# A change to a kernel

A Trainium2 kernel in Tile. Each change is traced through the code before it is run; then its result is given, and at the end why.

## The reference

~~~python
import math
import jax, jax.numpy as jnp
from jax import lax
import numpy as np
D_MODEL = 1024
BATCH = 1
SEQ = 512
DEPTH = 1
PLE_DIM = 256
CONV_CH = 512
CONV_WIDTH = 31
ATTN_HEADS = 4
ATTN_HD = 64
ATTN_VD = 2 * ATTN_HD
ATTN_QK = ATTN_HEADS * 2 * ATTN_HD
ATTN_W = ATTN_HEADS * ATTN_VD
POOL_CH = 512
POOL_WINDOWS = (2, 4, 8, 16)
POOL_GROUPS = 4
POOL_GC = POOL_CH // POOL_GROUPS
N_BRANCH = 3
D_FF = 4 * D_MODEL
REL_BUCKETS = 32
REL_MAX_DIST = 128
Q_BLOCK = 128
EPS = 1e-6
IN_SPLITS = (CONV_CH, CONV_CH, ATTN_QK, ATTN_QK, ATTN_W, POOL_CH, N_BRANCH * D_MODEL)
D_IN = CONV_CH * 2 + ATTN_QK * 2 + ATTN_W + POOL_CH + N_BRANCH * D_MODEL
kernel_name = "hybrid_gated_conv_diffattn_pool_block"
def rmsnorm(x, g):
    xf = x.astype(jnp.float32)
    y = xf * lax.rsqrt(jnp.mean(xf * xf, axis=-1, keepdims=True) + EPS) * g
    return y.astype(x.dtype)
def layernorm(x, g, b):
    xf = x.astype(jnp.float32)
    mu = jnp.mean(xf, axis=-1, keepdims=True)
    xc = xf - mu
    var = jnp.mean(xc * xc, axis=-1, keepdims=True)
    return (xc * lax.rsqrt(var + EPS) * g + b).astype(x.dtype)
def split_cols(t):
    out, off = [], 0
    for w in IN_SPLITS:
        out.append(t[..., off:off + w])
        off += w
    return out
def rel_bucket(dist):
    n = jnp.maximum(dist, 0)
    max_exact = REL_BUCKETS // 2
    nf = jnp.maximum(n, 1).astype(jnp.float32)
    large = max_exact + (jnp.log(nf / max_exact) / math.log(REL_MAX_DIST / max_exact)
                         * (REL_BUCKETS - max_exact)).astype(jnp.int32)
    large = jnp.minimum(large, REL_BUCKETS - 1)
    return jnp.where(n < max_exact, n, large)
def conv_module(a, b, w_dw, b_dw, ln_g, ln_b, w_pw):
    u = a * jax.nn.sigmoid(b)
    u = lax.conv_general_dilated(u, w_dw, window_strides=(1,),
                                 padding=[(CONV_WIDTH - 1, 0)],
                                 dimension_numbers=("NWC", "WIO", "NWC"),
                                 feature_group_count=CONV_CH) + b_dw
    u = jax.nn.silu(layernorm(u, ln_g, ln_b))
    return u @ w_pw
def diff_attention(q, k, v, rel_bias, lam_p, subln_g, lambda_init):
    B, S = q.shape[0], q.shape[1]
    lp = lam_p.astype(jnp.float32)
    lam = jnp.exp(jnp.sum(lp[0] * lp[1])) - jnp.exp(jnp.sum(lp[2] * lp[3])) + lambda_init
    q = q * (ATTN_HD ** -0.5)
    outs = []
    for start in range(0, S, Q_BLOCK):
        end = start + Q_BLOCK
        qb, kb, vb = q[:, start:end], k[:, :end], v[:, :end]
        logits = jnp.einsum("bqhmd,bkhmd->bhmqk", qb, kb).astype(jnp.float32)
        dist = jnp.arange(start, end)[:, None] - jnp.arange(end)[None, :]
        bias = rel_bias[rel_bucket(dist)].astype(jnp.float32)
        bias = jnp.transpose(bias, (2, 0, 1))[None, :, None]
        logits = jnp.where(dist >= 0, logits + bias, -1e30)
        probs = jax.nn.softmax(logits, axis=-1)
        attn = probs[:, :, 0] - lam * probs[:, :, 1]
        outs.append(jnp.einsum("bhqk,bkhe->bqhe", attn.astype(vb.dtype), vb))
    o = jnp.concatenate(outs, axis=1)
    o = rmsnorm(o, subln_g) * (1.0 - lambda_init)
    return o.reshape(B, S, ATTN_W)
def pool_mixer(u, w_group, scale, w_proj):
    B, S, _ = u.shape
    uf = u.astype(jnp.float32).reshape(B, S, POOL_GROUPS, POOL_GC)
    c = jnp.pad(jnp.cumsum(uf, axis=1), ((0, 0), (1, 0), (0, 0), (0, 0)))
    t = jnp.arange(S)
    groups = []
    for g, w in enumerate(POOL_WINDOWS):
        lo = jnp.maximum(t + 1 - w, 0)
        cnt = jnp.minimum(t + 1, w).astype(jnp.float32)[None, :, None]
        mean = (c[:, 1:, g] - c[:, lo, g]) / cnt
        groups.append(mean - uf[:, :, g])
    pooled = jnp.stack(groups, axis=2)
    y = jnp.einsum("bsgc,gcd->bsgd", pooled, w_group.astype(jnp.float32))
    y = (y.reshape(B, S, POOL_CH) * scale).astype(u.dtype)
    return y @ w_proj
def setup_inputs(seed: int = 0) -> dict:
    key = jax.random.key(seed)
    ks = jax.random.split(key, 32)
    f32 = jnp.float32
    def nrm(k, shape, fan_in):
        return jax.random.normal(k, shape, f32) * (fan_in ** -0.5)
    def gain(k, shape):
        return 1.0 + 0.05 * jax.random.normal(k, shape, f32)
    def small(k, shape):
        return 0.02 * jax.random.normal(k, shape, f32)
    L = DEPTH
    return {
        "x": jax.random.normal(ks[0], (BATCH, SEQ, D_MODEL), f32),
        "p": jax.random.normal(ks[1], (DEPTH, BATCH, SEQ, PLE_DIM), f32),
        "rel_bias": 0.5 * jax.random.normal(ks[2], (REL_BUCKETS, ATTN_HEADS), f32),
        "g_pre_mix": gain(ks[3], (L, D_MODEL)),
        "w_in": nrm(ks[4], (L, D_MODEL, D_IN), D_MODEL),
        "conv_dw_w": nrm(ks[5], (L, CONV_WIDTH, 1, CONV_CH), CONV_WIDTH),
        "conv_dw_b": small(ks[6], (L, CONV_CH)),
        "conv_ln_g": gain(ks[7], (L, CONV_CH)),
        "conv_ln_b": small(ks[8], (L, CONV_CH)),
        "w_conv_out": nrm(ks[9], (L, CONV_CH, D_MODEL), CONV_CH),
        "lam_p": 0.1 * jax.random.normal(ks[10], (L, 4, ATTN_HD), f32),
        "subln_g": gain(ks[11], (L, ATTN_VD)),
        "w_attn_out": nrm(ks[12], (L, ATTN_W, D_MODEL), ATTN_W),
        "pool_w": nrm(ks[13], (L, POOL_GROUPS, POOL_GC, POOL_GC), POOL_GC),
        "pool_scale": gain(ks[14], (L, POOL_CH)),
        "w_pool_out": nrm(ks[15], (L, POOL_CH, D_MODEL), POOL_CH),
        "w_out": nrm(ks[16], (L, D_MODEL, D_MODEL), D_MODEL),
        "g_post_mix": gain(ks[17], (L, D_MODEL)),
        "g_pre_mlp": gain(ks[18], (L, D_MODEL)),
        "w_mlp_in": nrm(ks[19], (L, D_MODEL, D_FF), D_MODEL),
        "w_mlp_out": nrm(ks[20], (L, D_FF, D_MODEL), D_FF),
        "g_post_mlp": gain(ks[21], (L, D_MODEL)),
        "w_ple_proj": nrm(ks[22], (L, PLE_DIM, D_MODEL), PLE_DIM),
        "w_ple_gate": nrm(ks[23], (L, D_MODEL, D_MODEL), D_MODEL),
    }
def reference(x, p, rel_bias, g_pre_mix, w_in, conv_dw_w, conv_dw_b, conv_ln_g, conv_ln_b,
              w_conv_out, lam_p, subln_g, w_attn_out, pool_w, pool_scale, w_pool_out,
              w_out, g_post_mix, g_pre_mlp, w_mlp_in, w_mlp_out, g_post_mlp,
              w_ple_proj, w_ple_gate):
    B, S, D = x.shape
    for i in range(DEPTH):
        lambda_init = 0.8 - 0.6 * math.exp(-0.3 * i)
        h = rmsnorm(x, g_pre_mix[i])
        ca, cb, q, k, v, pu, gl = split_cols(h @ w_in[i])
        y_conv = conv_module(ca, cb, conv_dw_w[i], conv_dw_b[i], conv_ln_g[i], conv_ln_b[i],
                             w_conv_out[i])
        o = diff_attention(q.reshape(B, S, ATTN_HEADS, 2, ATTN_HD),
                           k.reshape(B, S, ATTN_HEADS, 2, ATTN_HD),
                           v.reshape(B, S, ATTN_HEADS, ATTN_VD),
                           rel_bias, lam_p[i], subln_g[i], lambda_init)
        y_attn = o @ w_attn_out[i]
        y_pool = pool_mixer(pu, pool_w[i], pool_scale[i], w_pool_out[i])
        gates = jax.nn.sigmoid(gl).reshape(B, S, N_BRANCH, D)
        merged = gates[:, :, 0] * y_conv + gates[:, :, 1] * y_attn + gates[:, :, 2] * y_pool
        x = x + rmsnorm(merged @ w_out[i], g_post_mix[i])
        h = rmsnorm(x, g_pre_mlp[i])
        f = jnp.square(jax.nn.relu(h @ w_mlp_in[i])) @ w_mlp_out[i]
        x = x + rmsnorm(f, g_post_mlp[i])
        x = x + jax.nn.sigmoid(x @ w_ple_gate[i]) * (p[i] @ w_ple_proj[i])
    return x
_drawn_inputs = setup_inputs
def setup_inputs(seed=0):
    import zlib
    import numpy as np
    out = dict(_drawn_inputs(seed))
    spreads = {}
    factors = {'conv_dw_b': 3.995, 'conv_ln_g': 2.897, 'conv_ln_b': 8.0}
    for name, (base, spread) in spreads.items():
        noise = np.random.default_rng([zlib.crc32(name.encode()), seed]).standard_normal(out[name].shape)
        drawn = base * np.exp(spread * noise) if base else spread * noise
        out[name] = __import__('jax').numpy.asarray(drawn.astype(out[name].dtype))
    for name, factor in factors.items():
        out[name] = (out[name] * factor).astype(out[name].dtype)
    return out
~~~

## The kernel

This version passes the check below. Parts that the changes do not touch are left out, as marked.

~~~python
import math
from contextlib import ExitStack
import concourse.bass as bass
import concourse.tile as tile
from concourse import mybir
from concourse.masks import make_identity
from concourse._compat import with_exitstack
F32 = mybir.dt.float32
F32R = mybir.dt.float32r
AF = mybir.ActivationFunctionType
ALU = mybir.AluOpType
P = 128
S = 512
HALF = 256
D = 1024
KT = 8
DFF = 4096
NH = 4
CW = 31
WINDOWS = (2, 4, 8, 16)
# ... lines 21 to 27 stand in the diff
LN_G, LN_B, POOL_S = DW_B + 4, DW_B + 8, DW_B + 12
SUBLN = DW_B + 16
LAM = SUBLN + 1
CINV = LAM + 256
NPAR = CINV + 64
# ... lines 33 to 60 stand in the diff
    nc = tc.nc
    cp = ctx.enter_context(tc.tile_pool(name="cp", bufs=1))
    rawp = ctx.enter_context(tc.tile_pool(name="rawp", bufs=2))
# ... lines 64 to 73 stand in the diff
        uid[0] += 1
        return (pool or ap).tile([P, n], dt, tag=tag, name=f"{name}_{uid[0]}")
    def bank(tag="mm"):
        uid[0] += 1
        return ps.tile([P, S], F32, tag=tag, name=f"{tag}_{uid[0]}")
    def small(n, name):
        uid[0] += 1
        return sp.tile([P, n], F32, tag=f"{name}{n}", name=f"{name}_{uid[0]}", bufs=8)
    def mul_split(h, l, src, scale=1.0):
        nc.scalar.activation(out=h, in_=src, func=AF.Copy, scale=scale)
        nc.vector.scalar_tensor_tensor(out=l, in0=src, scalar=scale, in1=h.bitcast(F32),
                                       op0=ALU.mult, op1=ALU.subtract)
    def mm3(o, sh, sl, mh, ml, first, last):
        nc.tensor.matmul(out=o, lhsT=sh, rhs=mh, start=first, stop=False)
# ... lines 88 to 103 stand in the diff
    nc.sync.dma_start(out=oh_sb, in_=onehot)
    ident = cp.tile([P, P], F32, name="ident")
    make_identity(nc, ident)
    ones_col = cp.tile([P, 1], F32, name="ones_col")
    nc.vector.memset(ones_col, 1.0)
    mean_mat = cp.tile([P, P], F32, name="mean_mat")
    nc.vector.memset(mean_mat, 1.0 / S)
    neghalf = cp.tile([P, 4], F32, name="neghalf")
    nc.vector.memset(neghalf, -0.5)
    def pcol(c, n=1):
        return par_sb[:, c:c + n]
    def rstd_from(ssq, inv_n, n, name):
        c = small(n, name + "c")
        nc.vector.tensor_scalar(out=c, in0=ssq, scalar1=inv_n, scalar2=EPS, op0=ALU.mult, op1=ALU.add)
        r = small(n, name + "r")
        nc.gpsimd.tensor_tensor(out=r, in0=c, in1=neghalf[:, 0:n], op=ALU.pow)
        return r
    def rstd_pe(sq, lo, n, inv_n, rB, tag="at"):
        with tc.high_priority(offset=400):
            rstd_pe_(sq, lo, n, inv_n, rB, tag)
    def rstd_pe_(sq, lo, n, inv_n, rB, tag):
        b = bank(tag)
        for j in range(n):
            nc.tensor.matmul(out=b[:, j:j + 1], lhsT=sq[:, lo + j * P:lo + (j + 1) * P], rhs=ones_col,
                             start=True, stop=True)
        r = rstd_from(b[:, 0:n], inv_n, n, "pe")
        b2 = bank(tag)
        for j in range(n):
            nc.tensor.matmul(out=b2[:, j * P:(j + 1) * P], lhsT=r[:, j:j + 1].to_broadcast([P, P]),
                             rhs=ident, start=True, stop=True)
        nc.scalar.copy(out=rB[:, lo:lo + n * P], in_=b2[:, 0:n * P])
    scratch = {}
    def rstd_dma(sq, inv_n, name, tag="at"):
        with tc.high_priority(offset=400):
            return rstd_dma_(sq, inv_n, name, tag)
    def rstd_dma_(sq, inv_n, name, tag):
        b = bank(tag)
        nc.tensor.matmul(out=b[0:1, :], lhsT=ones_col, rhs=sq, start=True, stop=True)
        row = act_tile("row")[0:1, :]
        nc.scalar.copy(out=row, in_=b[0:1, :])
        d1 = dr.tile([1, S], F32, name=f"d1_{name}")
        d2 = dr.tile([P, 4], F32, name=f"d2_{name}")
        nc.gpsimd.dma_start(out=d1, in_=row)
        c4 = small(4, "c4")
        nc.gpsimd.dma_start(out=c4, in_=bass.AP(tensor=d1.tensor, offset=d1.offset, ap=[[4, P], [1, 4]]))
        r = rstd_from(c4, inv_n, 4, "dm")
        nc.gpsimd.dma_start(out=d2, in_=r)
        rB = act_tile("rB")
# ... lines 152 to 204 stand in the diff
        mul_split(h, l, x_t[kt], pcol(G_PRE_MIX + kt))
        xn.append((h, l))
    lam_t = cp.tile([P, 8], F32, name="lam_t")
    lam_s = cp.tile([P, 2, 64], F32, name="lam_s")
    for i in range(2):
        a0 = LAM + 128 * i
        nc.vector.tensor_tensor(out=lam_s[:, i, :], in0=pcol(a0, 64), in1=pcol(a0 + 64, 64), op=ALU.mult)
        nc.vector.reduce_sum(out=lam_t[:, i:i + 1], in_=lam_s[:, i, :], axis=mybir.AxisListType.X)
    nc.scalar.activation(out=lam_t[:, 2:4], in_=lam_t[:, 0:2], func=AF.Exp)
    nc.vector.tensor_tensor(out=lam_t[:, 4:5], in0=lam_t[:, 3:4], in1=lam_t[:, 2:3], op=ALU.subtract)
    nc.vector.tensor_scalar(out=lam_t[:, 5:6], in0=lam_t[:, 4:5], scalar1=-LAMBDA_INIT, scalar2=None, op0=ALU.add)
    neg_lam = lam_t[:, 5:6]
    sub_g = cp.tile([P, 1], F32, name="sub_g")
    nc.vector.tensor_scalar(out=sub_g, in0=pcol(SUBLN), scalar1=1.0 - LAMBDA_INIT, scalar2=None, op0=ALU.mult)
    rel_r = rawp.tile([NH, 640], F32, tag="raw", name="rel_r")
    nc.vector.memset(rel_r, NEG)
    b = bank("at")
    nc.tensor.matmul(out=b[0:NH, :], lhsT=rb_sb, rhs=oh_sb, start=True, stop=True)
    nc.scalar.copy(out=rel_r[:, 0:S], in_=b[0:NH, :])
    rel_d = dr.tile([NH, 640], F32, name="rel_d")
# ... lines 225 to 237 stand in the diff
        for b, sc in zip(bs, (ATT_SCALE, 1.0)):
            h, l = act_tile("qkh", F32R), act_tile("qkl", F32R)
            mul_split(h, l, b, sc)
            res.append((h, l))
        return res
    ATT_SCALE = 0.125
    v_hl = []
    o_hl = [None] * NH
    def load_bias(h):
        t = act_tile("bias")
        src = rep_d[h]
# ... lines 249 to 261 stand in the diff
            for ph in range(3):
                for m in range(2):
                    lhs = (qh, qh, ql)[ph][64 * m:64 * m + 64, qb * P:(qb + 1) * P]
# ... lines 265 to 283 stand in the diff
            nc.vector.tensor_tensor(out=c1, in0=rc[:, 1:2], in1=neg_lam, op=ALU.mult)
# ... lines 285 to 321 stand in the diff
    def evac_glu(bs):
        u = act_tile("u", n=S + CW - 1)
        nc.gpsimd.memset(u[:, 0:CW - 1], 0.0)
        sg = act_tile("sg")
        nc.scalar.activation(out=sg, in_=bs[1], func=AF.Sigmoid)
        nc.vector.tensor_tensor(out=u[:, CW - 1:], in0=bs[0], in1=sg, op=ALU.mult)
        return u
    def conv(ct, u):
        acc = act_tile("acc")
        w0 = DW_W + ct * CW
        nc.scalar.activation(out=acc, in_=u[:, 0:S], func=AF.Identity, scale=pcol(w0), bias=pcol(DW_B + ct))
        for k in range(1, CW):
            nc.vector.scalar_tensor_tensor(out=acc, in0=u[:, k:k + S], scalar=pcol(w0 + k), in1=acc,
                                           op0=ALU.mult, op1=ALU.add)
            yield 0.67
        c_acc[ct] = acc
    def conv_norm():
        def total(ts, name):
            t = act_tile(name)
            nc.vector.tensor_tensor(out=t, in0=ts[0], in1=ts[1], op=ALU.add)
            for z in ts[2:]:
                nc.vector.tensor_tensor(out=t, in0=t, in1=z, op=ALU.add)
            return t
        mu = bank("at")
        nc.tensor.matmul(out=mu, lhsT=mean_mat, rhs=total(c_acc, "csum"), start=True, stop=True)
        yield 1.8
        sqs = []
        for ct in range(4):
            nc.vector.tensor_tensor(out=c_acc[ct], in0=c_acc[ct], in1=mu, op=ALU.subtract)
            q = act_tile("csq")
            nc.scalar.activation(out=q, in_=c_acc[ct], func=AF.Square)
# ... lines 353 to 359 stand in the diff
            sg = act_tile("csg")
            nc.scalar.activation(out=sg, in_=a, func=AF.Sigmoid, scale=pcol(LN_G + ct), bias=pcol(LN_B + ct))
            nc.scalar.activation(out=a, in_=a, func=AF.Identity, scale=pcol(LN_G + ct), bias=pcol(LN_B + ct))
            nc.vector.tensor_tensor(out=a, in0=a, in1=sg, op=ALU.mult)
            hl = act_tile("ch", F32R), act_tile("cl", F32R)
            mul_split(*hl, a)
            c_hl[ct] = hl
            yield 1.9
    PADW = 16
    y_hl = [None] * 4
    pw_hl = []
    def evac_pool(bs):
        us = []
        for b in bs:
            u = act_tile("pu", n=PADW + S)
            nc.gpsimd.memset(u[:, 0:PADW], 0.0)
            nc.scalar.copy(out=u[:, PADW:], in_=b)
            us.append(u)
        return us
    def pool_group(g, u):
        w = WINDOWS[g]
        cur, step = u, 1
        while step < w:
            nxt = act_tile("win", n=PADW + S)
            lo = 2 * step - 1
            nc.vector.tensor_tensor(out=nxt[:, lo:], in0=cur[:, lo:], in1=cur[:, lo - step:PADW + S - step], op=ALU.add)
            cur, step = nxt, 2 * step
            yield 0.62
        d = act_tile("pd")
        nc.vector.scalar_tensor_tensor(out=d, in0=cur[:, PADW:], scalar=1.0 / w, in1=u[:, PADW:],
                                       op0=ALU.mult, op1=ALU.subtract)
        e = small(16, "pe")
        nc.vector.tensor_tensor(out=e[:, 0:w], in0=cur[:, PADW:PADW + w], in1=pcol(CINV + 16 * g, w), op=ALU.mult)
        nc.vector.tensor_tensor(out=d[:, 0:w], in0=e[:, 0:w], in1=u[:, PADW:PADW + w], op=ALU.subtract)
        h, l = act_tile("pdh", F32R), act_tile("pdl", F32R)
        mul_split(h, l, d)
        yield 1.6
        b = bank("at")
        wh, wl = pw_hl[0]
        mm3(b, wh[:, g * P:(g + 1) * P], wl[:, g * P:(g + 1) * P], h, l, True, True)
        hl = act_tile("yh", F32R), act_tile("yl", F32R)
# ... lines 401 to 448 stand in the diff
        return g
    ywt = [None]
    def y_mm(m, src):
        if m % 2 == 0:
            ywt[0] = next_chunk()
        wh, wl = ywt[0]
        b = bank()
        for kt in range(4):
            c0 = ((m % 2) * 4 + kt) * P
            mm3(b, wh[:, c0:c0 + P], wl[:, c0:c0 + P], *src[kt], kt == 0, kt == 3)
        return b
    def add_branch(m, g, b):
        with tc.high_priority(offset=300):
            if merged[m] is None:
                merged[m] = act_tile("merged")
                nc.vector.tensor_tensor(out=merged[m], in0=b, in1=g, op=ALU.mult)
            else:
# ... lines 466 to 494 stand in the diff
        hl = act_tile("mgh", F32R), act_tile("mgl", F32R)
        mul_split(*hl, merged[m])
        mg.append(hl)
    x_t = []
    for kt in range(KT):
        t = act_tile("x")
        nc.sync.dma_start(out=t, in_=xT[:, kt, :])
        x_t.append(t)
    HALVES = (slice(0, HALF), slice(HALF, S))
    def split_output(src, group, evac, done):
        cs = [next_chunk() for _ in range(4)]
        bs = [bank() for _ in range(4)]
        for kt in range(KT):
            for (wh, wl), b in zip(cs, bs):
                mm3(b, wh[:, kt * P:(kt + 1) * P], wl[:, kt * P:(kt + 1) * P], *src[kt], kt == 0, kt == KT - 1)
        for m in range(4):
            evac(m, bs[m], slice(0, S))
        cs = [next_chunk() for _ in range(4)]
        bs = [bank() for _ in range(4)]
        for hf in range(2):
            sl = HALVES[hf]
            for m in range(4):
                wh, wl = cs[m]
                for kt in range(KT):
                    mm3(bs[m][:, sl], wh[:, kt * P:(kt + 1) * P], wl[:, kt * P:(kt + 1) * P],
                        src[kt][0][:, sl], src[kt][1][:, sl], kt == 0, kt == KT - 1)
                evac(m + 4, bs[m], sl)
            done(hf)
    mix = [act_tile("mix") for _ in range(KT)]
    msum = act_tile("msum")
    def sum_squares(total, src, first, sl):
        if first:
            nc.scalar.activation(out=total[:, sl], in_=src, func=AF.Square)
        else:
            q = act_tile("sq")
            nc.scalar.activation(out=q[:, sl], in_=src, func=AF.Square)
            nc.vector.tensor_tensor(out=total[:, sl], in0=total[:, sl], in1=q[:, sl], op=ALU.add)
    def evac_mix(m, b, sl):
        sum_squares(msum, b[:, sl], m == 0, sl)
        nc.scalar.copy(out=mix[m][:, sl], in_=b[:, sl])
    xg = [(act_tile("xgh", F32R, "xn", xnp), act_tile("xgl", F32R, "xn", xnp)) for _ in range(KT)]
    mB = act_tile("mB")
    x1sum = act_tile("x1sum")
    def residual_half(hf, src, ssum, rB, gcol, xs):
        sl = HALVES[hf]
        rstd_pe(ssum, hf * HALF, 2, 1.0 / D, rB)
        for m in range(KT):
            nc.vector.scalar_tensor_tensor(out=src[m][:, sl], in0=src[m][:, sl], scalar=pcol(gcol + m),
                                           in1=rB[:, sl], op0=ALU.mult, op1=ALU.mult)
            nc.vector.tensor_tensor(out=xs[m][:, sl], in0=xs[m][:, sl], in1=src[m][:, sl], op=ALU.add)
            yield m, sl
    def mix_done(hf):
        for m, sl in residual_half(hf, mix, msum, mB, G_POST_MIX, x_t):
            mul_split(xg[m][0][:, sl], xg[m][1][:, sl], x_t[m][:, sl], pcol(G_PRE_MLP + m))
        for m in range(KT):
            sl = HALVES[hf]
            sum_squares(x1sum, x_t[m][:, sl], m == 0, sl)
    split_output(mg, None, evac_mix, mix_done)
    def side_by_side_halves(src):
        cs = [next_chunk() for _ in range(4)]
        bs = [bank() for _ in range(4)]
        for sl in HALVES:
            for kt in range(KT):
                for (wh, wl), b in zip(cs, bs):
                    mm3(b[:, sl], wh[:, kt * P:(kt + 1) * P], wl[:, kt * P:(kt + 1) * P],
                        src[kt][0][:, sl], src[kt][1][:, sl], kt == 0, kt == KT - 1)
        return bs
    def one_tile(src, tag="mm"):
        wh, wl = next_chunk()
        b = bank(tag)
        for kt in range(KT):
            mm3(b, wh[:, kt * P:(kt + 1) * P], wl[:, kt * P:(kt + 1) * P], *src[kt], kt == 0, kt == KT - 1)
        return b
    f = [act_tile("f") for _ in range(KT)]
# ... lines 569 to 571 left out
    def hidden(b):
        t = act_tile("t")
        nc.vector.scalar_tensor_tensor(out=t, in0=b, scalar=0.0, in1=rB2[0], op0=ALU.max, op1=ALU.mult)
        nc.scalar.activation(out=t, in_=t, func=AF.Square)
        hl = act_tile("sh", F32R), act_tile("sl", F32R)
        mul_split(*hl, t)
        return hl
    x2 = []
    def evac_f(m, b, sl):
        nc.vector.tensor_tensor(out=f[m][:, sl], in0=f[m][:, sl], in1=b[:, sl], op=ALU.add)
        sum_squares(fsum, f[m][:, sl], m == 0, sl)
    def f_done(hf):
        if not x2:
            x2.extend((act_tile("x2h", F32R, "xn", xnp), act_tile("x2l", F32R, "xn", xnp)) for _ in range(KT))
        for m, sl in residual_half(hf, f, fsum, fB, G_POST_MLP, x_t):
            mul_split(x2[m][0][:, sl], x2[m][1][:, sl], x_t[m][:, sl])
    for quarter in range(4):
        s_hl = []
        if quarter == 0:
            bs = side_by_side_halves(xg)
            rB2[0] = rstd_dma(x1sum, 1.0 / D, "x1")
            s_hl = [hidden(b) for b in bs]
            s_hl += [hidden(one_tile(xg, "at" if i < 2 else "mm")) for i in range(4)]
        else:
            s_hl = [hidden(one_tile(xg)) for _ in range(8)]
        if quarter < 3:
            for m in range(KT):
                b = one_tile(s_hl)
                if quarter == 0:
                    nc.scalar.copy(out=f[m], in_=b)
# ... lines 602 to 605 left out
    proj = []
    for m in range(KT):
        t = act_tile("proj2")
        nc.sync.dma_start(out=t, in_=proj_d[m])
        proj.append(t)
    def finish(m, b, sl):
        g = act_tile("pg")
        nc.scalar.activation(out=g[:, sl], in_=b[:, sl], func=AF.Sigmoid)
        nc.vector.tensor_tensor(out=g[:, sl], in0=g[:, sl], in1=proj[m][:, sl], op=ALU.mult)
        nc.vector.tensor_tensor(out=g[:, sl], in0=g[:, sl], in1=x_t[m][:, sl], op=ALU.add)
        nc.sync.dma_start(out=out[:, m, sl], in_=g[:, sl])
    for m, b in enumerate(side_by_side_halves(x2)):
        finish(m, b, slice(0, S))
    for m in range(4, KT):
        b = one_tile(x2, "at")
        finish(m, b, slice(0, S))
# ... lines 622 to 628 left out
def _layout(inp):
    import numpy as np
    g = {k: np.asarray(v) for k, v in inp.items()}
    f = np.float32
    def feat(a, n):
        return np.ascontiguousarray(a.T.reshape(n, P, S).transpose(1, 0, 2))
    def tiles(w):
        k, m = w.shape
        return w.reshape(k // P, P, m // P, P).transpose(2, 1, 0, 3)
    w_in = g["w_in"][0]
    cols = lambda a, n: w_in[:, a:a + n]
    m_tiles = lambda w: [t.reshape(P, -1) for t in tiles(w)]
    conv_a, conv_b = m_tiles(cols(0, 512)), m_tiles(cols(512, 512))
    q, k = m_tiles(cols(1024, 512)), m_tiles(cols(1536, 512))
    pool = m_tiles(cols(2560, 512))
    gates = m_tiles(cols(3072, 3072))
    v = cols(2048, 512).reshape(KT, P, 512).transpose(1, 0, 2)
    def pairs(w, n):
        t = tiles(w)
        return [t[i:i + n].transpose(1, 0, 2, 3).reshape(P, -1) for i in range(0, len(t), n)]
    ch = pairs(g["w_ple_proj"][0], 4)
    ch += [q[0], k[0]] + [v[:, 2 * i:2 * i + 2].reshape(P, -1) for i in range(4)]
    for i in range(4):
        ch += [conv_a[i], conv_b[i]]
        if i < 3:
            ch += [q[i + 1], k[i + 1]]
    ch += pool
    pw = np.zeros((P, 1024), f)
    pw[:, :512] = g["pool_w"][0].transpose(1, 0, 2).reshape(P, 512)
    ch += [pw]
    for br, w in ((2, "w_pool_out"), (1, "w_attn_out")):
        y = pairs(g[w][0], 2)
        for i in range(4):
            ch += gates[br * 8 + 2 * i:br * 8 + 2 * i + 2] + [y[i]]
    ch += gates[0:8] + pairs(g["w_conv_out"][0], 2)
    ch += m_tiles(g["w_out"][0])
    w1 = m_tiles(g["w_mlp_in"][0])
    for i in range(4):
        ch += w1[8 * i:8 * i + 8] + m_tiles(g["w_mlp_out"][0][1024 * i:1024 * i + 1024])
    ch += m_tiles(g["w_ple_gate"][0])
    if len(ch) % 2:
        ch.append(np.zeros((P, 1024), f))
    wts = np.ascontiguousarray(np.stack(ch).reshape(-1, 2, P, 1024).transpose(0, 2, 1, 3).reshape(-1, P, 2048))
    par = np.zeros((P, NPAR), f)
    vec = lambda a: a.reshape(-1, P).T
# ... lines 674 to 677 left out
    par[:, DW_W:DW_W + 4 * CW] = dw.reshape(CW, 4, P).transpose(2, 1, 0).reshape(P, -1)
# ... lines 679 to 681 left out
    par[:, LAM:LAM + 256] = g["lam_p"][0].reshape(1, 256)
    for i, w in enumerate(WINDOWS):
        par[:, CINV + 16 * i:CINV + 16 * i + 16] = (f(1.0) / np.minimum(np.arange(16) + 1, w).astype(f))[None]
    onehot = np.zeros((32, S), f)
    onehot[_rel_bucket(S - 1 - np.arange(S)), np.arange(S)] = 1.0
    return [feat(g["x"][0], KT), feat(g["p"][0, 0], 2), wts, par, np.ascontiguousarray(g["rel_bias"]), onehot]
_INS = ["xT", "pT", "wts", "par", "rel_bias", "onehot"]
_OUTS = [((P, KT, S), "float32")]
def kernel(**inputs):
# ... lines 691 to 697 left out
    for name, a in zip(_INS, _layout(inputs)):
        arrays[f"in_{name}_dram"] = a
        args.append(nc.dram_tensor(f"in_{name}_dram", a.shape, _mybir.dt.from_np(a.dtype), kind="ExternalInput").ap())
    for i, (shape, dtype) in enumerate(_OUTS):
        dt = _mybir.dt.from_np(_np.dtype(dtype))
        args.append(nc.dram_tensor(f"out_{i}_dram", shape, dt, kind="ExternalOutput").ap())
# ... lines 704 to 707 left out
    return _np.ascontiguousarray(got.transpose(2, 1, 0).reshape(1, S, D))
~~~

## The check

Each version is built for the chip and then run in the instruction-level simulator with its race detector on. The run must end, and the outputs must be finite and agree with the reference within bounds. A version can fail by a data race, a semaphore race, a deadlock, NaN or inf, wrong values, a read of memory that it has not written, or a refusal by the build. The simulator fills memory that was never written with NaN and refuses most reads of bytes that still belong to an earlier tile. Tile gives a tile its slot at its first write; tiles of one tag take their slots in the order in which the code first writes them, while other ready work may be reordered; a deadlock over slots is found when the kernel is built.

## Change 1, to the kernel above

~~~diff
--- before.py
+++ after.py
@@ -21,7 +21,6 @@
 EPS = 1e-6
 NEG = -1e30
 LAMBDA_INIT = 0.8 - 0.6 * math.exp(-0.3 * 0)
-AHEAD = 4
 G_PRE_MIX, G_POST_MIX, G_PRE_MLP, G_POST_MLP = 0, 8, 16, 24
 DW_W = 32
 DW_B = DW_W + 4 * CW
@@ -33,28 +32,39 @@
 class Weights:
     def __init__(self, tc, wdram, raw_pool, hl_pool):
         self.tc, self.nc, self.w = tc, tc.nc, wdram
-        self.raw_pool, self.hl_pool = raw_pool, hl_pool
+        self.raw_pool = raw_pool
+        self.turns = [hl_pool] * 5
         self.n = wdram.shape[0] * 2
-        self.done = 0
-        self.tiles = {}
-        self.raw = None
+        self.loaded = self.done = 0
+        self.tiles, self.raw = {}, {}
+    def load(self, i):
+        while self.loaded <= min(i, self.n - 1):
+            c = self.loaded
+            if c % 2 == 0:
+                self.raw[c // 2] = self.raw_pool.tile([P, 2048], F32, tag="raw", name=f"raw{c}")
+            t = self.raw[c // 2]
+            if c < 2:
+                cols = slice(c * 1024, c * 1024 + 1024)
+                self.nc.sync.dma_start(out=t[:, cols], in_=self.w[0][:, cols])
+            elif c % 2 == 0:
+                self.nc.sync.dma_start(out=t, in_=self.w[c // 2])
+            self.loaded += 1
     def upto(self, i):
         nc = self.nc
         while self.done <= min(i, self.n - 1):
             c = self.done
+            pool = self.turns[c % len(self.turns)]
             with self.tc.high_priority(offset=1000):
-                if c % 2 == 0:
-                    self.raw = self.raw_pool.tile([P, 2048], F32, tag="raw", name=f"raw{c}")
-                    nc.sync.dma_start(out=self.raw, in_=self.w[c // 2])
-                src = self.raw[:, (c % 2) * 1024:(c % 2) * 1024 + 1024]
-                wh = self.hl_pool.tile([P, 1024], F32R, tag="wh", name=f"wh{c}")
-                wl = self.hl_pool.tile([P, 1024], F32R, tag="wl", name=f"wl{c}")
+                self.load(c)
+                src = self.raw[c // 2][:, (c % 2) * 1024:(c % 2) * 1024 + 1024]
+                wh = pool.tile([P, 1024], F32R, tag="wh", name=f"wh{c}")
+                wl = pool.tile([P, 1024], F32R, tag="wl", name=f"wl{c}")
                 nc.scalar.copy(out=wh, in_=src)
                 nc.vector.tensor_tensor(out=wl, in0=src, in1=wh.bitcast(F32), op=ALU.subtract)
             self.tiles[c] = (wh, wl)
             self.done += 1
     def get(self, i):
-        self.upto(i + AHEAD)
+        self.upto(i + len(self.turns) - 1)
         return self.tiles[i]
 @with_exitstack
 def block_kernel(ctx: ExitStack, tc: tile.TileContext, xT, pT, wts, par, rel_bias, onehot, out):
@@ -64,10 +74,11 @@
     hlp = ctx.enter_context(tc.tile_pool(name="hlp", bufs=5))
     xnp = ctx.enter_context(tc.tile_pool(name="xnp", bufs=16))
     ap = ctx.enter_context(tc.tile_pool(name="ap", bufs=42))
-    atp = ctx.enter_context(tc.tile_pool(name="atp", bufs=4))
     sp = ctx.enter_context(tc.tile_pool(name="sp", bufs=4))
+    atp_ctx = ExitStack()
     ps = ctx.enter_context(tc.tile_pool(name="ps", bufs=4, space=bass.MemoryType.PSUM))
     dr = ctx.enter_context(tc.tile_pool(name="dr", bufs=1, space=bass.MemoryType.DRAM))
+    atp = atp_ctx.enter_context(tc.tile_pool(name="atp", bufs=4))
     W = Weights(tc, wts, rawp, hlp)
     uid = [0]
     def act_tile(name, dt=F32, tag="a", pool=None, n=S):
@@ -88,16 +99,16 @@
         nc.tensor.matmul(out=o, lhsT=sh, rhs=ml, start=False, stop=False)
         nc.tensor.matmul(out=o, lhsT=sl, rhs=mh, start=False, stop=last)
     p_sb = [act_tile("p") for _ in range(2)]
-    for kt in range(2):
-        nc.sync.dma_start(out=p_sb[kt], in_=pT[:, kt, :])
-    W.upto(1)
+    nc.sync.dma_start(out=p_sb[0], in_=pT[:, 0, :])
+    W.load(0)
+    nc.sync.dma_start(out=p_sb[1], in_=pT[:, 1, :])
+    x_t = [act_tile("x") for _ in range(KT)]
     par_sb = cp.tile([P, NPAR], F32, name="par_sb")
+    for kt in range(KT):
+        nc.sync.dma_start(out=x_t[kt], in_=xT[:, kt, :])
+        if kt == 3:
+            W.load(1)
     nc.sync.dma_start(out=par_sb, in_=par)
-    x_t = []
-    for kt in range(KT):
-        t = act_tile("x")
-        nc.sync.dma_start(out=t, in_=xT[:, kt, :])
-        x_t.append(t)
     rb_sb = cp.tile([32, NH], F32, name="rb_sb")
     nc.sync.dma_start(out=rb_sb, in_=rel_bias)
     oh_sb = act_tile("oh_sb")[0:32, :]
@@ -152,53 +163,69 @@
         nc.gpsimd.dma_start(out=rB, in_=bass.AP(tensor=d2.tensor, offset=d2.offset, ap=[[0, P], [1, S]]))
         return rB
     streams = []
-    def pump(budget):
-        while budget > 0 and streams:
+    credit = [0.0]
+    def run(g):
+        try:
+            return next(g)
+        except StopIteration:
+            if g in streams:
+                streams.remove(g)
+            return None
+    def tick(us):
+        credit[0] += us
+        blocked = 0
+        while credit[0] > 0 and streams and blocked < len(streams):
             g = streams.pop(0)
-            try:
-                budget -= next(g)
-                streams.append(g)
-            except StopIteration:
-                pass
+            streams.append(g)
+            c = run(g)
+            if c is None:
+                blocked += 1
+            else:
+                blocked = 0
+                credit[0] -= c
+        credit[0] = min(credit[0], 0.0)
     def drain(*gens):
         for g in gens:
-            for _ in g:
-                pass
-            if g in streams:
-                streams.remove(g)
+            while g in streams:
+                c = run(g)
+                assert c is not None or g not in streams
     chunk = [0]
     def next_chunk():
         c = W.get(chunk[0])
         chunk[0] += 1
         return c
-    W.upto(2)
+    W.upto(0)
     p_hl = []
     for kt in range(2):
         h, l = act_tile("ph", F32R), act_tile("pl", F32R)
         mul_split(h, l, p_sb[kt])
         p_hl.append((h, l))
-    proj_d = dr.tile([KT, P, S], F32, name="proj_d")
-    for m in range(KT):
-        if m % 4 == 0:
-            wh, wl = next_chunk()
-        b = bank()
-        for kt in range(2):
-            c0 = ((m % 4) * 2 + kt) * P
-            mm3(b, wh[:, c0:c0 + P], wl[:, c0:c0 + P], *p_hl[kt], kt == 0, kt == 1)
-        t = act_tile("proj")
-        nc.scalar.copy(out=t, in_=b)
-        nc.sync.dma_start(out=proj_d[m], in_=t)
     ssum = act_tile("ssum")
-    for kt in range(KT):
+    def add_square(kt):
         if kt == 0:
             nc.scalar.activation(out=ssum, in_=x_t[0], func=AF.Square)
         else:
             q = act_tile("sq")
             nc.scalar.activation(out=q, in_=x_t[kt], func=AF.Square)
             nc.vector.tensor_tensor(out=ssum, in0=ssum, in1=q, op=ALU.add)
+    proj_d = dr.tile([KT, P, S], F32, name="proj_d")
+    for m in range(KT):
+        if m % 4 == 0:
+            W.upto(m // 4)
+            wh, wl = W.tiles[m // 4]
+            chunk[0] += 1
+        b = bank()
+        for kt in range(2):
+            c0 = ((m % 4) * 2 + kt) * P
+            mm3(b, wh[:, c0:c0 + P], wl[:, c0:c0 + P], *p_hl[kt], kt == 0, kt == 1)
+        add_square(m)
+        t = act_tile("proj")
+        nc.vector.tensor_copy(out=t, in_=b)
+        nc.gpsimd.dma_start(out=proj_d[m], in_=t)
     rB = act_tile("rB")
     rstd_pe(ssum, 0, 4, 1.0 / D, rB)
     xn = []
+    W.upto(3)
     for kt in range(KT):
         h, l = act_tile("xnh", F32R, "xn", xnp), act_tile("xnl", F32R, "xn", xnp)
         nc.vector.tensor_tensor(out=x_t[kt], in0=x_t[kt], in1=rB, op=ALU.mult)
@@ -225,13 +252,14 @@
     nc.sync.dma_start(out=rel_d, in_=rel_r)
     rep_d = dr.tile([NH, P, 640], F32, name="rep_d")
     nc.sync.dma_start(out=rep_d, in_=bass.AP(tensor=rel_d.tensor, offset=rel_d.offset, ap=[[640, NH], [0, P], [1, 640]]))
-    def project(n, evac):
+    def project(n, evac, rate=0.6):
         cs = [next_chunk() for _ in range(n)]
         bs = [bank() for _ in range(n)]
         for kt in range(KT):
             for (wh, wl), b in zip(cs, bs):
                 mm3(b, wh[:, kt * P:(kt + 1) * P], wl[:, kt * P:(kt + 1) * P], *xn[kt], kt == 0, kt == KT - 1)
-        with tc.high_priority(offset=300):
+            tick(0.65 * n * rate)
+        with tc.high_priority(offset=100):
             return evac(bs)
     def evac_qk(bs):
         res = []
@@ -249,13 +277,12 @@
         nc.sync.dma_start(out=t, in_=bass.AP(tensor=src.tensor, offset=src.offset + P - 1, ap=[[639, P], [1, S]]))
         return t
     biases = [load_bias(0)]
-    def attention(h, qk):
-        (qh, ql), (kh, kl) = qk
-        bias = biases[h]
-        if h + 1 < NH:
-            biases.append(load_bias(h + 1))
-        ob = None
-        for qb in range(4):
+    qk = []
+    def attention():
+        state = {}
+        def logits(i):
+            h, qb = divmod(i, 4)
+            (qh, ql), (kh, kl) = qk[h]
             n = (qb + 1) * P
             nn = max(n, HALF)
             lg = [bank("at") for _ in range(2)]
@@ -265,19 +292,20 @@
                     rhs = (kh, kl, kh)[ph][64 * m:64 * m + 64, 0:nn]
                     nc.tensor.matmul(out=lg[m][:, 0:nn], lhsT=lhs, rhs=rhs, start=ph == 0, stop=ph == 2)
             mx, sm = small(2, "mx"), small(2, "sm")
-            e = []
+            e = [act_tile("lg") for _ in range(2)]
             for m in range(2):
-                t = act_tile("lg")
-                nc.vector.tensor_tensor_reduce(out=t[:, 0:n], in0=lg[m][:, 0:n], in1=bias[:, S - n:S],
+                nc.vector.tensor_tensor_reduce(out=e[m][:, 0:n], in0=lg[m][:, 0:n], in1=biases[h][:, S - n:S],
                                                op0=ALU.add, op1=ALU.max, scale=1.0, scalar=-3.0e38,
                                                accum_out=mx[:, m:m + 1])
-                e.append(t)
             nm = small(2, "nm")
             nc.vector.tensor_scalar(out=nm, in0=mx, scalar1=-1.0, scalar2=None, op0=ALU.mult)
             for m in range(2):
                 nc.scalar.activation(out=e[m][:, 0:n], in_=e[m][:, 0:n], func=AF.Exp, bias=nm[:, m:m + 1],
                                      accum_out=sm[:, m:m + 1])
-            yield 2.2 * n / S + 0.2
+            state[i] = (e, sm)
+        def combine(i):
+            n = (i % 4 + 1) * P
+            e, sm = state[i]
             rc = small(2, "rc")
             nc.vector.reciprocal(out=rc, in_=sm)
             c1 = small(1, "c1")
@@ -285,37 +313,72 @@
             nc.scalar.activation(out=e[0][:, 0:n], in_=e[0][:, 0:n], func=AF.Copy, scale=rc[:, 0:1])
             nc.vector.scalar_tensor_tensor(out=e[0][:, 0:n], in0=e[1][:, 0:n], scalar=c1, in1=e[0][:, 0:n],
                                            op0=ALU.mult, op1=ALU.add)
+        def transpose(i):
+            qb = i % 4
+            e = state.pop(i)[0][0]
             tp = bank("at")
             for j in range(qb + 1):
-                nc.tensor.transpose(out=tp[:, j * P:(j + 1) * P], in_=e[0][:, j * P:(j + 1) * P], identity=ident)
-            nk = qb + 1 + (qb % 2 == 0)
+                nc.tensor.transpose(out=tp[:, j * P:(j + 1) * P], in_=e[:, j * P:(j + 1) * P], identity=ident)
             if qb % 2 == 0:
                 uid[0] += 1
-                at = [atp.tile([P, 4, HALF], F32R, tag="at", name=f"at{i}_{uid[0]}") for i in range(2)]
-                for t in at:
-                    nc.gpsimd.memset(t[:, nk - 1, 0:P].bitcast(F32), 0.0)
+                state["at"] = [atp.tile([P, 4, HALF], F32R, tag="at", name=f"at{z}_{uid[0]}") for z in range(2)]
+                for t in state["at"]:
+                    nc.gpsimd.memset(t[:, qb + 1, 0:P].bitcast(F32), 0.0)
             c0 = (qb % 2) * P
-            dst = [t[:, 0:qb + 1, c0:c0 + P] for t in at]
-            mul_split(dst[0], dst[1], tp[:, 0:n].rearrange("p (j q) -> p j q", q=P))
-            yield 0.8 * n / S + 0.7 * n / S + 0.2
-            if qb % 2 == 0:
-                continue
-            if ob is None:
-                ob = bank("at")
+            dst = [t[:, 0:qb + 1, c0:c0 + P] for t in state["at"]]
+            mul_split(dst[0], dst[1], tp[:, 0:(qb + 1) * P].rearrange("p (j q) -> p j q", q=P))
+        def values(i):
+            h, qb = divmod(i, 4)
+            if qb == 1:
+                state["ob"] = bank("at")
+            ob, at = state["ob"], state["at"]
             q0 = (qb - 1) * P
-            for j in range(nk):
+            for j in range(qb + 1):
                 vh, vl = (t[:, h * P:(h + 1) * P] for t in v_hl[j])
-                mm3(ob[:, q0:q0 + HALF], vh, vl, at[0][:, j, :], at[1][:, j, :], j == 0, j == nk - 1)
-        sq, o = act_tile("osq"), act_tile("o")
-        nc.scalar.activation(out=sq, in_=ob, func=AF.Square)
-        nc.scalar.copy(out=o, in_=ob)
-        yield 0.1
-        rB = rstd_dma(sq, 1.0 / P, f"sub{h}")
-        yield 0.1
-        nc.vector.scalar_tensor_tensor(out=o, in0=o, scalar=sub_g, in1=rB, op0=ALU.mult, op1=ALU.mult)
-        hl = act_tile("oh", F32R), act_tile("ol", F32R)
-        mul_split(*hl, o)
-        o_hl[h] = hl
+                mm3(ob[:, q0:q0 + HALF], vh, vl, at[0][:, j, :], at[1][:, j, :], j == 0, j == qb)
+            if qb == 3:
+                sq, o = act_tile("osq"), act_tile("o")
+                nc.scalar.activation(out=sq, in_=ob, func=AF.Square)
+                nc.scalar.copy(out=o, in_=ob)
+                state["o"] = (sq, o)
+        def normalize(h):
+            sq, o = state["o"]
+            rB = rstd_dma(sq, 1.0 / P, f"sub{h}")
+            state["fin", h] = (o, rB)
+        def finish(h):
+            o, rB = state.pop(("fin", h))
+            nc.vector.scalar_tensor_tensor(out=o, in0=o, scalar=sub_g, in1=rB, op0=ALU.mult, op1=ALU.mult)
+            hl = act_tile("oh", F32R), act_tile("ol", F32R)
+            mul_split(*hl, o)
+            o_hl[h] = hl
+        n = 4 * NH
+        for i in range(n + 3):
+            h, qb = divmod(i, 4)
+            if i < n:
+                while len(qk) <= h:
+                    yield None
+                if qb == 0 and h + 1 < NH:
+                    biases.append(load_bias(h + 1))
+                logits(i)
+                yield 2.5 * (qb + 1) / 4 + 0.2
+            if 0 < i <= n:
+                combine(i - 1)
+                yield 0.66 * ((i - 1) % 4 + 1) / 4 + 0.2
+            if 2 < i <= n + 2 and (i - 3) % 2 == 1:
+                values(i - 3)
+                yield 0.3
+                if (i - 3) % 4 == 3:
+                    normalize((i - 3) // 4)
+                    yield 0.3
+            if 1 < i <= n + 1:
+                transpose(i - 2)
+                yield 0.66 * ((i - 2) % 4 + 1) / 4 + 0.1
+            if i % 4 == 1 and i >= 9:
+                finish((i - 9) // 4)
+                yield 1.4
+        for z in range(6):
+            yield 1.0
+        finish(NH - 1)
         yield 1.4
     c_acc = [None] * 4
     c_hl = [None] * 4
@@ -353,7 +416,8 @@
             sqs.append(q)
         yield 2.5
         rB = rstd_dma(total(sqs, "csq2"), 1.0 / S, "ln")
-        yield 1.8
+        for z in range(12):
+            yield 1.0
         for ct in range(4):
             a = c_acc[ct]
             nc.vector.tensor_tensor(out=a, in0=a, in1=rB, op=ALU.mult)
@@ -401,48 +465,43 @@
         mul_split(*hl, b, pcol(POOL_S + g))
         y_hl[g] = hl
         yield 0.7
-    qk0 = project(2, evac_qk)
-    cs = [next_chunk() for _ in range(4)]
-    bs = [bank() for _ in range(4)]
-    for kt in range(KT):
-        wh, wl = cs[kt // 2]
-        c0 = (kt % 2) * S
-        for tb in range(4):
-            sh, sl = (t[:, tb * P:(tb + 1) * P] for t in xn[kt])
-            mm3(bs[tb], sh, sl, wh[:, c0:c0 + S], wl[:, c0:c0 + S], kt == 0, kt == KT - 1)
-    with tc.high_priority(offset=300):
-        for b in bs:
-            hl = act_tile("vh", F32R), act_tile("vl", F32R)
-            mul_split(*hl, b)
-            v_hl.append(hl)
-    att = [attention(0, qk0)]
+    def project_v():
+        cs = [next_chunk() for _ in range(4)]
+        bs = [bank() for _ in range(4)]
+        for kt in range(KT):
+            wh, wl = cs[kt // 2]
+            c0 = (kt % 2) * S
+            for tb in range(4):
+                sh, sl = (t[:, tb * P:(tb + 1) * P] for t in xn[kt])
+                mm3(bs[tb], sh, sl, wh[:, c0:c0 + S], wl[:, c0:c0 + S], kt == 0, kt == KT - 1)
+            tick(0.65 * 4 * 0.6)
+        with tc.high_priority(offset=100):
+            for b in bs:
+                hl = act_tile("vh", F32R), act_tile("vl", F32R)
+                mul_split(*hl, b)
+                v_hl.append(hl)
     conv_g = []
-    streams.append(att[0])
-    STEP = 3.4
     for i in range(4):
         u = project(2, evac_glu)
         conv_g.append(conv(i, u))
         streams.append(conv_g[i])
-        pump(2 * STEP)
-        if i < 3:
-            qk = project(2, evac_qk)
-            drain(att[i])
-            att.append(attention(i + 1, qk))
-            streams.insert(0, att[i + 1])
-            pump(2 * STEP)
+        qk_i = project(2, evac_qk)
+        if i == 0:
+            project_v()
+            att_g = attention()
+            streams.append(att_g)
+        qk.append(qk_i)
     pus = project(4, evac_pool)
-    pw = next_chunk()
-    pw_hl.append(pw)
+    pw_hl.append(next_chunk())
     pools = [pool_group(g, u) for g, u in enumerate(pus)]
-    for g in pools:
-        streams.insert(0, g)
-    pump(4 * STEP)
+    streams.extend(pools)
     merged = [None] * KT
     def gate_mm():
         wh, wl = next_chunk()
         b = bank()
         for kt in range(KT):
             mm3(b, wh[:, kt * P:(kt + 1) * P], wl[:, kt * P:(kt + 1) * P], *xn[kt], kt == 0, kt == KT - 1)
+            tick(0.65 * 0.5)
         g = act_tile("gate")
         with tc.high_priority(offset=300):
             nc.scalar.activation(out=g, in_=b, func=AF.Sigmoid)
@@ -466,29 +525,28 @@
                 nc.vector.tensor_tensor(out=g, in0=b, in1=g, op=ALU.mult)
                 nc.vector.tensor_tensor(out=merged[m], in0=merged[m], in1=g, op=ALU.add)
     for br in range(2):
-        if br == 0:
-            drain(*pools)
-            src = y_hl
-        else:
-            drain(*att)
-            src = o_hl
         for m in range(0, KT, 2):
             gs = [gate_mm(), gate_mm()]
+            if m == 0:
+                drain(*(pools if br == 0 else [att_g]))
             for i in range(2):
-                add_branch(m + i, gs[i], y_mm(m + i, src))
-            pump(3 * STEP - 2.5)
+                add_branch(m + i, gs[i], y_mm(m + i, y_hl if br == 0 else o_hl))
+                tick(1.0)
     gs = []
     norm_g = None
     for m in range(KT):
-        gs.append(gate_mm())
-        pump(STEP)
-        if not streams and norm_g is None:
+        if norm_g is None and not any(g in streams for g in conv_g):
             norm_g = conv_norm()
             streams.append(norm_g)
+        gs.append(gate_mm())
     drain(*conv_g)
     if norm_g is None:
         norm_g = conv_norm()
+        streams.append(norm_g)
     drain(norm_g)
+    atp_ctx.close()
+    hlp2 = ctx.enter_context(tc.tile_pool(name="hlp2", bufs=2))
+    W.turns = [hlp] * 5 + [hlp2] * 2
     mg = []
     for m in range(KT):
         add_branch(m, gs[m], y_mm(m, c_hl))
~~~

### Trace

1. The hunks, in order.
 - `AHEAD` goes. `get` uses `len(self.turns) - 1`, which is 4 at first.
 - `Weights` splits off `load` (tag `raw`, 2 slots) and picks a pool by `self.turns[c % len(self.turns)]` (tags `wh`, `wl`).
 - `atp` moves to its own `ExitStack`, entered last.
 - Input loads are reordered: `p_sb`, chunk 0, `x_t`, chunk 1, `par_sb`.
 - `pump` becomes `tick`/`run`/`drain`.
 - The projection of `p` interleaves `add_square`. Its evacuation moves to the vector engine and its store to the gpsimd queue.
 - `project` calls `tick` for each kt.
 - `attention` becomes one software-pipelined generator (tags `a`, `at`, PSUM `at`).
 - `conv_norm` yields more often.
 - The v projection moves into `project_v`. The main loop runs glu first, then qk, then v at i = 0.
 - Gates call `tick`, and pools drain after two gates.
 - `atp` closes, `hlp2` opens, and `turns` grows to 7.
 - No hunk touches `_layout`.

2. Loads. `W.load(0)` makes `raw0` and writes columns 0:1024. `W.load(1)` has c = 1, takes `self.raw[0]`, and writes 1024:2048. `upto(0)` calls `load(0)`, which does nothing because `loaded` is 1 or more, and reads columns 0:1024. `upto(1)` reads the other half after its DMA. c = 2 makes a new raw tile and loads it whole. c = 3 only counts. `min(i, self.n - 1)` bounds both loops. Every half is written under the name that is read.

3. Early chunk use. `W.upto(m // 4)` with `W.tiles[m // 4]` takes chunks 0 and 1, and `chunk[0] += 1` runs at m = 0 and m = 4. `chunk[0]` is therefore 2 after the loop. `W.upto(3)` then makes chunks 2 and 3. `rel_r` shares tag `raw` after raw0 and raw2. It waits for the copies of chunks 0 and 1, which need nothing later. No cycle starts here.

4. Projection of `p`. `nc.vector.tensor_copy(out=t, in_=b)` reads fp32 PSUM into SBUF, which is legal. The gpsimd queue then moves SBUF to DRAM with no cast. The later `nc.sync.dma_start(out=t, in_=proj_d[m])` is on another queue, but `proj_d` is a tile and its dependency carries a semaphore. This closes.

5. Do the chunks that the new main loop takes hold the weights it expects? `_layout` starts with `pairs(g["w_ple_proj"][0], 4)`. The weight is 256 x 1024, so there are 8 column tiles and 2 chunks, numbers 0 and 1. Next comes `ch += [q[0], k[0]] + [v[:, 2 * i:2 * i + 2]...]`, giving chunk 2 = q0, chunk 3 = k0, and chunks 4 to 7 = v. The loop then gives 8, 9 = conv_a0, conv_b0; 10, 11 = q1, k1; 12, 13 = conv_a1, conv_b1; 14, 15 = q2, k2; 16, 17 = conv_a2, conv_b2; 18, 19 = q3, k3; and 20, 21 = conv_a3, conv_b3.

6. The kernel's side of the same count. The old code ran `qk0 = project(2, evac_qk)` on 2 and 3, then v on 4 to 7, then glu on 8 and 9, which matches. The new code begins with `u = project(2, evac_glu)` at i = 0, so `next_chunk` gives 2 and 3, which are q0 and k0. The conv input becomes q0 · sigmoid(k0). Then `qk_i = project(2, evac_qk)` takes 4 and 5, which are v chunks laid out as two kt rows of 512 columns and not as eight 128-column blocks. `project_v` takes 6 and 7 (the last half of v) and 8 and 9 (conv_a0 and conv_b0).

7. Middle and last trips. At i = 1, glu takes 10 and 11 (q1, k1) and qk takes 12 and 13 (conv_a1, conv_b1). At i = 3, glu takes 18 and 19 (q3, k3) and qk takes 20 and 21 (conv_a3, conv_b3). Both orders use 20 chunks, so pool starts at 22 in both and everything from pool onward is aligned. The shapes are all [128, 1024], so nothing stops the run. All four heads and all four conv tiles are computed from the wrong weights.

8. Could the host compensate in left-out lines? The statements that build `ch` and `wts` are printed in full. The left-out ranges nearby lie inside the parameter packing and the argument set-up, and no hunk changes them. The mismatch stands.

9. Do the wrong weights give NaN? Logits subtract their row maximum before `Exp`, the mask is -1e30, and sums are at least about 1. The conv layernorm has EPS in `rstd_from`. The values stay finite.

10. Attention pipeline. At step i the order is logits(i), combine(i-1), values(i-3), transpose(i-2). For values(1) at i = 4, transpose(0) ran at i = 2 and transpose(1) at i = 3, and transpose(2) replaces `state["at"]` only afterwards. `normalize(0)` runs at i = 6 and `finish(0)` at i = 9. `normalize(3)` runs at i = 18, and `finish(NH - 1)` follows the loop. The memset at `qb + 1` covers j = 1 and j = 3, the blocks that the even half never writes. `yield None` ends once `qk` has four entries, so the assert in `drain` holds.

11. PSUM tag `at`, 4 slots. `ob` is held from values(1) to values(3) while two logits banks and one `tp` pass through: 1 + 2 + 1 = 4. The short-lived ones release on their own. No cycle shows here.

12. `pw_hl` chunk. The two `gate_mm` calls before the drain trace a write of the chunk five later ahead of the pool matmuls. That write waits for a free slot, while the two gates need only chunks already made. No cycle.

13. Tag `a`, 42 slots. Following the credits, about 31 tiles are live at the last qk, about 35 after pool evacuation, and about 41 or 42 while pools drain. In the first gate branch the v, qk, y, acc and merged tiles come near 42. Conv steps need no new tile, so the u tiles release freely. The last y matmuls need only banks. The margin is thin, and this estimate shows no definite cycle. A slot deadlock remains possible.

14. Pool swap. `atp` holds 4 x 4096 = 16384 bytes, and `hlp2` holds 2 x 2 x 4096 = 16384. `att_g` is drained before the close. Any seven consecutive chunks put five in `hlp` and two in `hlp2`, and a group of four consecutive chunks fits. Among the chunks themselves, a new one waits only for older ones during the changeover.

15. Weighing. The certain fault is the chunk order: glu reads q0/k0 and qk reads v on every schedule. The output is finite and far off in two of three branches. A deadlock on tag `a` would be met earlier, at build, but it is only possible. The forecast is wrong values.

Verdict before the run: it gives wrong values (chance of passing: 3 in 100).

### Result

The version gave wrong values.

~~~text
output 0 (1, 512, 1024): relative error 7.991e-01 (under 2e-2 is asked for); farthest at (0, 156, 721): 3.8247740268707275 for -3.4892213344573975
~~~

## Trying a fix

Steps 5 to 7 found it: the new main loop takes glu, qk, then `project_v` at i = 0, while `_layout` packs `q[0], k[0]` and v first. The 7.991e-01 against 2e-2 over (1, 512, 1024) fits. `_layout` must pack in the new order; restoring the old loop would undo the change.

~~~diff
--- before.py
+++ after.py
@@ -706,9 +706,8 @@
         return [t[i:i + n].transpose(1, 0, 2, 3).reshape(P, -1) for i in range(0, len(t), n)]
     ch = pairs(g["w_ple_proj"][0], 4)
-    ch += [q[0], k[0]] + [v[:, 2 * i:2 * i + 2].reshape(P, -1) for i in range(4)]
     for i in range(4):
-        ch += [conv_a[i], conv_b[i]]
-        if i < 3:
-            ch += [q[i + 1], k[i + 1]]
+        ch += [conv_a[i], conv_b[i], q[i], k[i]]
+        if i == 0:
+            ch += [v[:, 2 * j:2 * j + 2].reshape(P, -1) for j in range(4)]
     ch += pool
     pw = np.zeros((P, 1024), f)
~~~

Chunks 2 and 3 become conv_a0 and conv_b0, 4 and 5 q0 and k0, 6 to 9 v, and 10 to 21 the other three trips. The count stays 20, so `pool` still starts at 22 and all later chunks keep their numbers. Only host data moves: instructions, slots and waits are unchanged, and the failing run already reached its outputs. The risk left is a second numeric fault that the wrong weights hid, in the attention pipeline for example; the trace found none. Chance of passing: 94 in 100.

The patched version passed the check.

The pass confirms that the packing order was the fault and that no second numeric fault showed behind it; the patched version was not run on a chip. The patch cures the fault. It adds no order between engines and gives up no part of the change, since its hunk edits `_layout` alone. The code shows no further place to mend: from `ch += pool` on, packing and draws already agreed.

## Why change 1 failed

The n-th entry of `ch` has to be the chunk that the n-th draw expects. The rule comes from the kernel's own code: `next_chunk()` only counts upward and knows no weight by name. Before the change the kernel drew q/k, v and then glu, just as `_layout` packed them, and nothing else tied the two lists together. A chip would compute the same wrong products, since the data itself is misplaced.

The trace in hindsight. The forecast was right. Steps 5 to 7 decided it, by numbering `ch` against the draws, and step 8 rightly found the packing lines printed in full. Step 13 rests on estimates: its live counts of "about 31", "about 35" and "about 41 or 42" are not a derived schedule. The first result settles the doubt it left open, since a version that delivers an output was built without a slot deadlock. It also bears out step 9, as the farthest value shown is finite. The patched version keeps the same pools and generators, so whatever margin tag `a` has is the same there, and it was enough for the build.

To carry over. When a change reorders calls that draw weights from a running index, number the host's packed list and the kernel's draws side by side, because equal shapes and an equal total hide a permutation.
